# A change to a kernel

A Trainium2 kernel in raw Bass. Each change is traced through the code before it is run; then its result is given, and at the end why.

## The inputs

From the reference program:

~~~python
D_MODEL = 1024
BATCH = 1
SEQ = 256
DEPTH = 2
DEC_BATCH = 8
DEC_SEQ = 8
PAST_LEN = 1024
PAGE_SIZE = 128
HEAD_DIM = 64
ATTN_W = D_MODEL // 2
N_Q_HEADS = ATTN_W // HEAD_DIM
N_KV_HEADS = N_Q_HEADS // 4
Q_GROUP = N_Q_HEADS // N_KV_HEADS
KV_W = N_KV_HEADS * HEAD_DIM
WINDOW = 128
BLOCK = 128
ROT_DIM = HEAD_DIM // 4
ROPE_THETA = 500000.0
SSM_W = D_MODEL - ATTN_W
SSM_GROUP_CH = 16
N_SSM_GROUPS = SSM_W // SSM_GROUP_CH
SSM_STATE = 64
DT_MIN = 1e-3
DT_MAX = 1e-1
MIX_W = ATTN_W + SSM_W
IN_W = ATTN_W + 2 * KV_W + ATTN_W + 2 * SSM_W
SPLIT_IDX = (ATTN_W, ATTN_W + KV_W, ATTN_W + 2 * KV_W, 2 * ATTN_W + 2 * KV_W,
             2 * ATTN_W + 2 * KV_W + SSM_W)
EPS = 1e-6
NEG_INF = -1e30
kernel_name = "hymba_swa_sink_s5_adaln_step"
~~~

The reference program's inputs, by name, type and shape:

~~~text
x_prompt: float32 [1, 256, 1024]
x_sample: float32 [8, 8, 1024]
cache_k: float32 [2, 8, 128, 2, 64]
cache_v: float32 [2, 8, 128, 2, 64]
state_ssm_re: float32 [2, 8, 32, 64]
state_ssm_im: float32 [2, 8, 32, 64]
c_prompt: float32 [1, 1024]
c_sample: float32 [8, 1024]
norm_g: float32 [2, 1024]
w_ada: float32 [2, 1024, 3072]
b_ada: float32 [2, 3072]
w_in: float32 [2, 1024, 2304]
attn_sinks: float32 [2, 8]
ssm_a_re: float32 [2, 32, 64]
ssm_a_im: float32 [2, 32, 64]
ssm_log_dt: float32 [2, 32]
ssm_b_re: float32 [2, 32, 64, 16]
ssm_b_im: float32 [2, 32, 64, 16]
ssm_c_re: float32 [2, 32, 16, 64]
ssm_c_im: float32 [2, 32, 16, 64]
ssm_d: float32 [2, 32, 16]
w_glu: float32 [2, 512, 512]
b_glu: float32 [2, 512]
w_out: float32 [2, 1024, 1024]
final_g: float32 [1024]
~~~

## The kernel

This version passes the check below. Parts that the changes do not touch are left out, as marked.

~~~python
from contextlib import ExitStack
import numpy as np
import concourse.bass as bass
from concourse import mybir
from concourse.alu_op_type import AluOpType as ALU
F32 = mybir.dt.float32
F32R = mybir.dt.float32r
ACT = mybir.ActivationFunctionType
AX = mybir.AxisListType
P = 128
D = 1024
KT = D // P
DEPTH = 2
SEQ = 256
# ... lines 15 to 17 left out
TOK = SEQ + NS
J = TOK // T
JP = SEQ // T
PAD = 16
NPAIR = 2 * J + PAD
HD = 64
NQ = 4
KV = 2
WIN = 128
COL_K, COL_V, COL_ZA, COL_U, COL_ZS = 512, 640, 768, 1280, 1792
NI = 16
GC = 16
NST = 64
G = 2 * NI
MT = 4
# ... lines 33 to 35 left out
CT = 1 + NB
# ... lines 37 to 53 left out
AROW = 32
# ... lines 55 to 58 left out
QUADS = ((("q1", 1, 0), ("za0", 1, 1), ("za2", 0, 4), ("zs0", 1, 2), ("zs3", 0, 5), ("out3", 1, 3)),
         (("za2", 1, 4), ("zs3", 1, 5)))
QUAD_LOADS = ({"q1": 0, "za2": 1, "zs0": 2, "zs3": 3, "glu1": 4, "out5": 5}, {"za0": 0, "glu1": 1})
EARLY = (["ss0", "ss1", "u0", "u1"], ["u2", "u3", "u0", "u1"])
EARLY_AT = "out3"
CACHES_AT = "q1"
SKEW_AT = (["zs1"] * T,
           ["za1", "za1", "za2", "za2", "za3", "za3", "zs0", "zs0"])
GATES_AT = (8, 12)
HL = 2
def chunk_units(x):
    return [f"ss{4 * x + n}" if x < 4 else f"gate{4 * x - 16 + n}" for n in range(4)]
# ... lines 71 to 77 left out
PROJ_LAYER = ([f"u{m}" for m in range(4)] + [f"q{m}" for m in range(4)] + ["k", "v"]
              + [f"za{m}" for m in range(4)] + [f"zs{m}" for m in range(4)]
              + [f"glu{m}" for m in range(4)] + [f"out{m}" for m in range(8)])
LAST_PROJ_JOBS = ["yT4", "yT5"]
LAST_JOBS = ["yT0", "yT1", "yT2", "rmsF", "yT3"]
# ... lines 83 to 89 stand in the diff
def work_jobs():
# ... lines 91 to 101 stand in the diff
        jobs += [(l, x) for x in (("kcT0", "kcT1", "rope3", "rope4", "vT", "K0") if l == 0 else
                                  ("kcT0", "kcT1", "K0", "rope3", "rope4", "vT"))]
        if ahead:
            jobs.append((l + 1, "at1"))
        jobs += [(l, x) for x in ("ktok", "sc00", "sc01", *[f"y{n}" for n in range(4)],
                                  "sc10", "sc11", "sc12", "sc13", "ss0", "ss1", "at4", "state")]
        if ahead:
            jobs.append((l + 1, "at2"))
        jobs += [(l, x) for x in ("PT0", "PT1", "PT2", "PT3", "at5", "PT4", "PT5", "PTc", "PTn", "pv0", "pv1", "pvs")]
        if ahead:
            jobs.append((l + 1, "at3"))
    return jobs + [(DEPTH, job) for job in LAST_JOBS]
def constants():
# ... lines 115 to 121 left out
    for kv in range(KV):
# ... lines 123 to 141 left out
class Ring:
    def __init__(self, banks, filled, emptied, jobs):
        self.banks, self.n = banks, len(banks)
        self._filled, self._emptied = filled, emptied
        self.place = {job: q for q, job in enumerate(jobs)}
# ... lines 147 to 149 left out
    def bank(self, l, job):
        return self.banks[self._at(l, job)[0]]
# ... lines 152 to 154 left out
    def ready(self, l, job):
        b, k = self._at(l, job)
        return self._filled[b], k + 1
    def taken(self, l, job):
        b, k = self._at(l, job)
        return self._emptied[b], k + 1
    def filled(self, l, job):
        return self._filled[self._at(l, job)[0]]
    def emptied(self, l, job):
        return self._emptied[self._at(l, job)[0]]
class Steps:
    def __init__(self, eng, sem):
        self.eng, self.sem, self.n = eng, sem, 0
    def add(self, ins):
        self.n += 1
        ins.then_inc(self.sem, 1)
    def wait(self):
        self.eng.wait_ge(self.sem, self.n)
    def restart(self):
        if self.n:
            self.wait()
# ... lines 176 to 197 left out
def build(nc, a, out):
    ctx = ExitStack()
    with ctx:
        def sb(name, shape, dt=F32):
            return ctx.enter_context(nc.sbuf_tensor(name, shape, dt))
        def sem(name):
            return ctx.enter_context(nc.semaphore(name))
# ... lines 205 to 238 left out
        WB = R2[:, :].rearrange("p (n r i q) -> p n r i q", n=4, r=2, i=4)
# ... lines 240 to 244 left out
        h0 = R3[:, 1024:1024 + 2 * P].rearrange("p (r q) -> p r q", r=2)
# ... lines 246 to 268 left out
        stage = hn[:, :, :].rearrange("p a b -> p (a b)")[:, 0:4 * P].rearrange("p (n q) -> p n q", n=4)
        ga = sb("ga", [P, MT, TOK])
        gs = sb("gs", [P, MT, TOK])
# ... lines 272 to 278 left out
        epsb = sb("epsb", [P, 1])
        warm = sb("warm", [P, 1])
        sm = sb("sm", [P, 3, 5, 8])
# ... lines 282 to 334 left out
        kv_stored, state_stored, cache_copied, y_stored = (sem(n) for n in
                                                            ("kv_stored", "state_stored", "cache_copied", "y_stored"))
# ... lines 337 to 339 left out
        work = Ring(banks[3:8], [sem(f"work_filled{b}") for b in range(5)],
                    [sem(f"work_emptied{b}") for b in range(5)], work_jobs())
        def normed_at(l, k):
            return (norm_done, l * (KT - 1) + k + 1) if k < KT - 1 else work.taken(l, "rb")
# ... lines 344 to 349 stand in the diff
        ssm_exp = sem("ssm_exp")
        ssm_val = sem("ssm_val")
        ssm_ready = sem("ssm_ready")
        x_ready = sem("x_ready")
# ... lines 354 to 363 left out
        max_ready, p_exp, p_ready = sem("max_ready"), sem("p_exp"), sem("p_ready")
# ... lines 365 to 371 left out
        def _(sp):
# ... lines 373 to 375 left out
            def load(l, unit):
# ... lines 377 to 382 left out
                if kind in ("ss", "gate"):
                    sp.dma_start(dst.rearrange("p (k c) -> p k c", k=2), ada_rows(l, kind, m)).then_inc(landed, 16)
                elif kind in ("q", "za"):
                    for kv in reversed(range(KV)):
                        c0 = (0 if kind == "q" else COL_ZA) + kv * NQ * HD + m * HD
                        src = a["w_in"][l, :, c0:c0 + HD].rearrange("(k p) c -> p k c", p=P)
                        sp.dma_start(tiles[:, :, kv * HD:(kv + 1) * HD], src).then_inc(landed, 16)
# ... lines 390 to 393 left out
                elif kind == "glu":
                    src = a["w_glu"][l, :, m * 2 * P:(m + 1) * 2 * P].rearrange("(k p) c -> p k c", p=P)
                    sp.dma_start(dst.rearrange("p (k c) -> p k c", k=MT), src).then_inc(landed, 16)
                else:
                    for kv in range(KV):
                        r0 = kv * NQ * HD
                        src = a["w_out"][l, r0:r0 + NQ * HD, m * P:(m + 1) * P].rearrange("(k p) c -> p k c", p=HD)
                        sp.dma_start(tiles[kv * HD:(kv + 1) * HD, 0:MT, :], src).then_inc(landed, 16)
                    src = a["w_out"][l, MT * P:, m * P:(m + 1) * P].rearrange("(k p) c -> p k c", p=P)
                    sp.dma_start(tiles[:, MT:KT, :], src).then_inc(landed, 16)
            def caches(l):
                own = slice(l, l + 1)
# ... lines 406 to 408 left out
                for r, name in enumerate(("state_ssm_re", "state_ssm_im")):
                    src = a[name][own].rearrange("o b (i h) p -> (o b i) (h p)", h=2)
                    sp.dma_start(h0[:, r, :], src).then_inc(h0_in, 16)
# ... lines 412 to 415 left out
            def skew(l, s):
                if s == 0:
                    sp.wait_ge(zeros_set, 4)
                    sp.wait_ge(*work.taken(l, "K0"))
# ... lines 420 to 438 left out
            def y_turns(l):
                for n in range(4):
                    sp.wait_ge(*work.taken(l, f"y{n}"))
                for t in range(1, T, 2):
                    sp.dma_start(y_dram[:, :, t, :].rearrange("g c j -> c g j"), Ysb[t * GC:(t + 1) * GC])\
                        .then_inc(y_out, 16)
                sp.wait_ge(y_out, (l + 1) * 128)
                sp.wait_ge(skew_in, (l + 1) * 2 * T * 16)
# ... lines 447 to 452 stand in the diff
                    .then_inc(vcache_in, 16)
            sp.dma_start(crow[0:1, :], a["c_prompt"]).then_inc(cond_in, 16)
            sp.dma_start(crow[1:CT, :], a["c_sample"]).then_inc(cond_in, 16)
            for name, r0, r1 in (("norm_g", R_G, R_BADA), ("b_ada", R_BADA, R_BGLU), ("b_glu", R_BGLU, R_D)):
# ... lines 457 to 475 left out
            load(0, "u1")
# ... lines 477 to 488 left out
            for own, unit in UNITS[14:]:
# ... lines 490 to 496 left out
                if unit == "k":
                    u_turns(l)
                if unit in QUAD_LOADS[l]:
                    load_quad(l, QUAD_LOADS[l][unit])
# ... lines 501 to 512 stand in the diff
                return nc.tensor.matmul(out_, lhsT, rhs, start=start, stop=stop, skip_group_check=free)
            pe.wait_ge(const_in, 16)
            pe.wait_ge(silu_r, 1)
            b = work.bank(0, "cT")
            for k in range(KT):
# ... lines 518 to 535 left out
            def turn_inputs_B():
                pe.wait_ge(b_in, 16 * 2)
                for n in range(2):
                    b = proj.bank(0, f"BT{n}")
                    for c in range(8):
                        src = Braw[:, n * 8 + c:2048:GC]
                        ins = nc.tensor.transpose(b[:, c * 64:(c + 1) * 64], src, ident[0:64, 0:64])
# ... lines 543 to 552 left out
            def turn_sinks():
# ... lines 554 to 556 left out
                mm(b[:, 0:DEPTH * KV], sel, sinkc, True, True).then_inc(sinks_turned, 1)
            def sum_squares(l, job, layers):
# ... lines 559 to 562 left out
                for rows, tile, t0 in ((slice(0, P), 0, 0), (slice(0, P), 1, P), (slice(0, NS), 2, SEQ),
                                       (slice(NS, P), 2, SEQ)):
                    o, toks = work.bank(l, job)[rows, tile:tile + 1], slice(t0, t0 + rows.stop - rows.start)
# ... lines 566 to 568 left out
            def spread_root(l):
                pe.wait_ge(rstd_done, l + 1)
                pe.wait_ge(*work.room(l, "rb"))
                for tile, rows in enumerate((P, P, NS)):
                    ins = mm(work.bank(l, "rb")[:, tile * P:tile * P + rows],
                             rstd[0:rows, 0, tile:tile + 1].to_broadcast([rows, P]), ident[0:rows, 0:rows], True, True)
                ins.then_inc(work.filled(l, "rb"), 1)
            def modulation(l, unit):
# ... lines 577 to 581 left out
                src = place(l, unit)
# ... lines 583 to 588 left out
            def turn_modulation(l, x):
                pe.wait_ge(*ada.taken(l, f"am{x}"))
# ... lines 591 to 613 left out
            def project_two(l, jobs, tiles):
                first = tiles[0] == 0
                for job, k in [(job, k) for k in tiles for job in jobs] if first else \
# ... lines 617 to 620 left out
                    if first or job == jobs[0]:
                        pe.wait_ge(h_ready, l * KT + k + 1)
                    ins = split_passes(proj.bank(l, job)[:, 0:TOK], job, k, slice(k * P, (k + 1) * P), k,
# ... lines 624 to 626 left out
            def rope(l, n):
# ... lines 628 to 631 left out
                pe.wait_ge(*proj.taken(l, f"q{n}" if n < 4 else "k"))
                mm(work.bank(l, job)[:, 0:TOK], rot, qraw[:, n % 2, :], True, True).then_inc(work.filled(l, job), 1)
            def turn_B(l, n):
                job, r, q = f"WB{n}", n % 2, n // 2
                pe.wait_ge(*work.room(l, job))
                pe.wait_ge(wb_ready, l * 8 + n + 1)
                b = work.bank(l, job)
                for i in range(4):
                    ins = nc.tensor.transpose(b[:, i * P:(i + 1) * P], WB[:, q, r, i, :], ident)
                ins.then_inc(work.filled(l, job), 1)
            def values(l):
                pe.wait_ge(*proj.taken(l, "v"))
# ... lines 644 to 648 left out
            for l in range(DEPTH):
                if l == 0:
                    pe.wait_ge(*work.taken(0, "cT"))
                    for m in range(4):
                        modulation(0, f"ss{m}")
                    sum_squares(0, "rms", 1)
# ... lines 655 to 663 left out
                    project_two(0, ("u0", "u1"), range(4))
                    for m in range(12, 16):
                        modulation(0, f"ss{m}")
                        if m == 13:
                            turn_modulation(0, 2)
                    turn_modulation(0, 3)
                    project_two(0, ("u0", "u1"), range(4, KT))
# ... lines 671 to 679 stand in the diff
                    turn_B(l, n)
                for m in range(2, 4):
                    project(l, f"u{m}")
                for n in TURNED_AFTER[l].get("u3", ()):
                    turn_B(l, n)
                for m in range(4):
# ... lines 686 to 689 left out
                    for n in TURNED_AFTER[l].get(f"q{m}", ()):
                        turn_B(l, n)
                    if m == 2:
                        pe.wait_ge(h0_in, l * 32 + 32)
                        pe.wait_ge(*work.room(l, "h0"))
                        for r in range(2):
                            ins = nc.tensor.transpose(work.bank(l, "h0")[:, r * P:(r + 1) * P], h0[:, r, :], ident)
                        ins.then_inc(work.filled(l, "h0"), 1)
# ... lines 698 to 700 left out
                for n in range(8):
                    job, r, q = f"S{n}", n % 2, n // 2
                    pe.wait_ge(*work.room(l, job))
                    pe.wait_ge(*work.taken(l, f"WB{n}"))
                    for i in range(4):
                        g = 2 * (4 * q + i)
                        ins = mm(work.bank(l, job)[:, i * NPAIR:(i + 1) * NPAIR], WB[:, q, r, i, :],
# ... lines 708 to 742 left out
                pe.wait_ge(*work.taken(l, "rope4"))
# ... lines 744 to 794 left out
                for kv in range(KV):
# ... lines 796 to 798 left out
                    pe.wait_ge(*work.taken(l, "kcT0"))
                    pe.wait_ge(*work.taken(l, "kcT1"))
# ... lines 801 to 810 left out
                pe.wait_ge(*work.room(l, "state"))
# ... lines 812 to 818 left out
                ins.then_inc(work.filled(l, "state"), 1)
                pe.wait_ge(*work.taken(l, "vT"))
# ... lines 821 to 825 left out
                def turn_probabilities(tiles):
                    for n in tiles:
# ... lines 828 to 830 left out
                        for i in range(NQ):
                            src = P0[:, kv, i, :] if n < 2 else P1[:, kv, i, (n // 2 - 1) * P:(n // 2) * P]
# ... lines 833 to 861 left out
                for job, parts in (("pv0", ((0, 0),)), ("pv1", ((1, 0), (2, 1)))):
                    pe.wait_ge(*work.room(l, job))
                    for n, _ in parts:
                        for kv in range(KV):
                            pe.wait_ge(*work.taken(l, f"PT{2 * n + kv}"))
# ... lines 867 to 872 left out
                pe.wait_ge(*work.taken(l, "PTc"))
                pe.wait_ge(*work.taken(l, "PTn"))
# ... lines 875 to 919 left out
        def _(act):
# ... lines 921 to 927 left out
            def first_rows(tiles):
                for k in tiles:
                    act.wait_ge(*work.ready(0, f"xT{k}"))
                    fn(xT[:, k, :], work.bank(0, f"xT{k}")[:, 0:TOK], ACT.Copy).then_inc(work.emptied(0, f"xT{k}"), 1)
                    act.wait_ge(*work.taken(0, f"xT{k}"))
# ... lines 933 to 935 left out
            def inputs_B():
                for n in range(2):
                    act.wait_ge(*proj.ready(0, f"BT{n}"))
                    src = proj.bank(0, f"BT{n}")[:, :].rearrange("p (c w) -> p w c", c=8)
                    for r in range(2):
                        dst = Bsb[:, :, r, :, n * 8:(n + 1) * 8]
                        ins = fn(dst, src[:, r * W:(r + 1) * W, :].rearrange("p (l i) c -> p l i c", l=DEPTH), ACT.Copy)
                        if r == 1:
                            ins.then_inc(proj.emptied(0, f"BT{n}"), 1)
                        else:
                            step.add(ins)
            def inputs_C():
                for n in range(4):
                    l, r = n // 2, n % 2
                    act.wait_ge(*work.ready(0, f"CT{n}"))
                    for h in range(2):
                        rows = slice(h * NST, (h + 1) * NST)
                        src = work.bank(0, f"CT{n}")[rows, :].rearrange("p (i h c) -> p i h c", h=2, c=GC)[:, :, h, :]
                        ins = fn(Csb[rows, l, r], src, ACT.Copy, scale=(-1.0 if r else 1.0))
                        if h == 1:
                            ins.then_inc(work.emptied(0, f"CT{n}"), 1)
                        else:
                            step.add(ins)
                step.wait()
# ... lines 960 to 965 left out
            fn(zz[:, 3, :], rowsT[:, P + 2 * W:P + 3 * W], ACT.Exp).then_inc(ssm_val, 1)
            act.wait_ge(ssm_exp, 2)
            fn(zz[:, 6, :], zz[:, 4, :], ACT.Exp).then_inc(ssm_val, 1)
            def hi_part(l, n):
                unit = DENSE[n]
                act.wait_ge(loaded_of(l, unit), loads_at(l, unit))
                if n >= HL or l:
                    before, old = (l, DENSE[n - HL]) if n >= HL else (l - 1, DENSE[n - HL])
                    if old.startswith("glu"):
                        act.wait_ge(*proj.ready(before, f"glu{2 * int(old[3:]) + 1}"))
                    else:
                        act.wait_ge(*proj.ready(before, old))
                fn(w_hi[:, n % HL, :], place(l, unit), ACT.Copy).then_inc(hi_done, 1)
            def root(l, job):
                act.wait_ge(*work.ready(l, job))
                fn(rstd[:, 0, 0:3], work.bank(l, job)[:, 0:3], ACT.Sqrt, bias=epsb[:, 0:1]).then_inc(rstd_raw, 1)
            act.wait_ge(mean_set, 3)
            def modulation_rows(l, x):
                unit = f"ss{4 * x + 3}" if x < 4 else f"gate{4 * x - 13}"
# ... lines 985 to 988 left out
                    act.wait_ge(*work.ready(before, f"at{job[2:]}"))
                fn(arow_of(l, x), ada.bank(l, f"am{x}")[:, :], ACT.Copy).then_inc(ada.emptied(l, f"am{x}"), 1)
            def fetch_table():
                step.add(fn(warm[:, 0:1], epsb[:, 0:1], ACT.Sqrt))
# ... lines 993 to 998 stand in the diff
                    ssm_sines()
                    modulation_rows(0, 1)
# ... lines 1001 to 1018 stand in the diff
                        if k >= 2:
                            act.wait_ge(h_ready, l * KT + k - 1)
                        fn(hf[:, k % 2, 0:SEQ], xn(k)[:, 0:SEQ], ACT.Identity,
                           scale=mod[:, KT + k, 0:1], bias=mod[:, k, 0:1]).then_inc(hp_done, 1)
                    for k in (pair, pair + 1):
                        act.wait_ge(hs_done, l * KT + k + 1)
                        act.wait_ge(hp_done, l * KT + k + 1)
                        fn(h_hi[:, k, :], hf[:, k % 2, :], ACT.Copy).then_inc(hhi_done, 1)
                for m in range(4):
                    act.wait_ge(*proj.ready(l, f"u{m}"))
                    fn(u_sb[:, m], proj.bank(l, f"u{m}")[:, 0:TOK].rearrange("p (j t) -> p t j", t=T), ACT.Copy)\
                        .then_inc(proj.emptied(l, f"u{m}"), 1)
                    hi_part(l, m + 2)
                    act.wait_ge(*proj.taken(l, f"u{m}"))
                    act.dma_start(u_dram[m * 8:(m + 1) * 8].rearrange("g c t j -> (g c) (t j)"),
                                  u_sb[:, m].rearrange("p t j -> p (t j)")).then_inc(u_out, 16)
                    if (l, m) == (0, 1):
# ... lines 1036 to 1038 left out
                        for h in range(2):
                            rows = slice(h * NST, (h + 1) * NST)
                            fn(Bblk[rows, :, :, h, :], Bbar[rows], ACT.Copy).then_inc(blocks_set, 1)
                    for n in TURNED_AFTER[l].get(f"u{m}", ()):
                        turned_B(n)
                def raw_rows(n, job):
                    act.wait_ge(*proj.ready(l, job))
                    if n >= 2:
                        act.wait_ge(*work.taken(l, f"rope{n - 2}"))
                    fn(qraw[:, n % 2, :], proj.bank(l, job)[:, 0:TOK], ACT.Copy).then_inc(proj.emptied(l, job), 1)
                for m in range(4):
# ... lines 1050 to 1052 left out
                    hi_part(l, 6 + m)
                    for n in TURNED_AFTER[l].get(f"q{m}", ()):
                        turned_B(n)
# ... lines 1056 to 1060 left out
                for n in range(8):
                    job, r, q = f"S{n}", n % 2, n // 2
                    act.wait_ge(*work.ready(l, job))
                    for h in range(2):
                        rows = slice(h * NST, (h + 1) * NST)
                        src = work.bank(l, job)[rows, 0:4 * NPAIR].rearrange(
                            "p (i x) -> p i x", i=4)[:, :, h * J:(h + 1) * J]
                        ins = fn(Ssb[rows, r, 4 * q:4 * q + 4, :], src, ACT.Copy)
                        if h == 1:
                            ins.then_inc(work.emptied(l, job), 1)
                        else:
                            step.add(ins)
                for n in range(2):
                    act.wait_ge(*work.ready(l, f"kcT{n}"))
                    fn(kcT[:, 4 * n:4 * n + 4, :], work.bank(l, f"kcT{n}")[:, :].rearrange("p (b w) -> p b w", b=4),
                       ACT.Copy).then_inc(work.emptied(l, f"kcT{n}"), 1)
                def kernel_rows():
                        act.wait_ge(*work.ready(l, "K0"))
                        for q in range(4):
                            ins = fn(Ksb[0:2 * GC, 4 * q:4 * q + 4, :],
                                     work.bank(l, "K0")[q * 2 * GC:(q + 1) * 2 * GC, :].rearrange("p (n x) -> p n x", n=4),
                                     ACT.Copy)
                            if q == 3:
                                ins.then_inc(work.emptied(l, "K0"), 1)
                            else:
                                step.add(ins)
                        step.wait()
# ... lines 1088 to 1090 left out
                hi_part(l, 10)
                raw_rows(5, "v")
                hi_part(l, 11)
                act.wait_ge(*work.ready(l, "vT"))
                step.add(fn(vtok[:, 0:2, :], work.bank(l, "vT")[:, 0:2 * P].rearrange("p (n q) -> p n q", n=2), ACT.Copy))
                fn(vtok[0:NS, 2, :], work.bank(l, "vT")[0:NS, 2 * P:3 * P], ACT.Copy).then_inc(work.emptied(l, "vT"), 1)
                def gate(n, job):
                    act.wait_ge(*proj.ready(l, job))
                    if n >= 2:
                        before = f"za{n - 2}" if n - 2 < 4 else f"zs{n - 6}"
                        act.wait_ge(*proj.taken(l, before))
                    fn(ez[:, n % 2, :], proj.bank(l, job)[:, 0:TOK], ACT.Tanh, scale=0.5).then_inc(gate_tanh, 1)
                own = slice(l, l + 1)
                for m in range(2):
                    gate(m, f"za{m}")
                    if m == 0 and l + 1 < DEPTH:
                        modulation_rows(l + 1, 1)
                    hi_part(l, 12 + m)
# ... lines 1109 to 1111 left out
                step.add(fn(ktok[:, 0, :], work.bank(l, "ktok")[:, 0:P], ACT.Copy))
                fn(ktok[0:NS, 1, :], work.bank(l, "ktok")[0:NS, P:2 * P], ACT.Copy).then_inc(work.emptied(l, "ktok"), 1)
                step.wait()
                act.wait_ge(*work.taken(l, "ktok"))
                for prompt, sample, src, new in ((out[2], out[6], ktok, 1), (out[3], out[7], vtok, 2)):
                    act.dma_start(prompt[own].rearrange("o b w v d -> (o b w) (v d)"), src[:, new - 1, :])\
                        .then_inc(kv_stored, 16)
                    act.dma_start(sample[own, :, WIN - T:WIN].rearrange("o b t v d -> (o b) t (v d)"),
                                  src[0:NS, new, :]).then_inc(kv_stored, 16)
                for m in range(2, 4):
                    gate(m, f"za{m}")
# ... lines 1123 to 1137 stand in the diff
                    act.wait_ge(*work.ready(l, f"y{n}"))
                    src = work.bank(l, f"y{n}")[:, 0:4 * NPAIR].rearrange("p (q x) -> p q x", q=4)[:, :, 0:2 * J]
                    fn(Ysb[:, 8 * n:8 * n + 8, :].rearrange("p (q h) j -> p q (h j)", h=2), src, ACT.Copy).then_inc(work.emptied(l, f"y{n}"), 1)
                def gelu_square(m):
                    act.wait_ge(y1_ready, l * MT + m + 1)
                    if m >= 2:
                        act.wait_ge(yg_ready, l * MT + m - 1)
                    fn(ge[:, m % 2, :], ycp[:, m, :], ACT.Square).then_inc(y_sq, 1)
                def gelu_tanh(m):
                    act.wait_ge(y_arg, l * MT + m + 1)
                    fn(ge[:, m % 2, :], ge[:, m % 2, :], ACT.Tanh, scale=GELU_A * GELU_B).then_inc(y_tanh, 1)
                def gelu_hi(m):
                    act.wait_ge(yg_ready, l * MT + m + 1)
                    fn(h_hi[:, MT + m, :], yg[:, m, :], ACT.Copy, scale=0.5).then_inc(yghi, 1)
                def turned_probabilities(n):
                    act.wait_ge(*work.ready(l, f"PT{n}"))
                    fn(PT[:, n // 2, n % 2, :], work.bank(l, f"PT{n}")[:, :], ACT.Copy)\
                        .then_inc(work.emptied(l, f"PT{n}"), 1)
                for n in range(4):
                    act.wait_ge(*work.taken(l, f"y{n}"))
                for t in range(0, T, 2):
                    act.dma_start(y_dram[:, :, t, :].rearrange("g c j -> c g j"), Ysb[t * GC:(t + 1) * GC])\
# ... lines 1160 to 1194 stand in the diff
                act.wait_ge(state_stored, (l + 1) * 64)
                modulation_rows(l, 5)
                hi_part(l, 19)
                for n in range(4):
                    turned_probabilities(n)
                for pair in ((0, 1), (2, 3)):
                    for m in pair:
                        act.wait_ge(*proj.ready(l, f"glu{m}"))
                        if m < 2:
                            act.wait_ge(*proj.taken(l, f"zs{2 + m}"))
                        else:
                            act.wait_ge(gated, l * MT + m - 1)
                        fn(ez[:, m % 2, :], proj.bank(l, f"glu{m}")[:, 0:TOK], ACT.Tanh, scale=0.5,
                           bias=hbglu[:, l, m:m + 1]).then_inc(proj.emptied(l, f"glu{m}"), 1)
                    if pair[0] == 0:
                        hi_part(l, 20)
# ... lines 1211 to 1213 left out
                fn(PTc, work.bank(l, "PTc")[:, :].rearrange("p (v b q) -> p v b q", v=KV, b=2), ACT.Copy)\
                    .then_inc(work.emptied(l, "PTc"), 1)
                act.wait_ge(*work.ready(l, "PTn"))
                fn(PTn[0:NS], work.bank(l, "PTn")[0:NS, :].rearrange("p (v b q) -> p v b q", v=KV, b=2), ACT.Copy)\
                    .then_inc(work.emptied(l, "PTn"), 1)
                for m in range(MT):
                    act.wait_ge(gated, l * MT + m + 1)
                    fn(h_hi[:, MT + m, :], gs[:, m, :], ACT.Copy, scale=0.125).then_inc(mixhi, 1)
                hi_part(l, 21)
                for job, toks in (("pv0", slice(0, P)), ("pv1", slice(P, SEQ)), ("pvs", slice(SEQ, TOK))):
                    act.wait_ge(*work.taken(l, job))
                    fn(h_hi[:, 0:MT, toks], ga[:, :, toks], ACT.Copy, scale=0.5).then_inc(mixhi, 1)
                for m in range(8):
                    if m < 6:
                        hi_part(l, 22 + m)
                    elif m == 6 and l + 1 < DEPTH:
                        hi_part(l + 1, 0)
# ... lines 1231 to 1238 left out
                if l + 1 < DEPTH:
                    hi_part(l + 1, 1)
                act.wait_ge(kv_stored, (l + 1) * 64)
                step.wait()
# ... lines 1243 to 1245 left out
            for half in range(2):
                cols = slice(half * 512, (half + 1) * 512)
                for tile in range(3):
                    n, rows = 3 * half + tile, P if tile < 2 else NS
                    if n % 2 == 0:
                        ring = output_ring(n)
                        act.wait_ge(*ring.ready(DEPTH, f"yT{n}"))
                        fn(ybuf[0:rows, tile, cols], ring.bank(DEPTH, f"yT{n}")[0:rows, :], ACT.Copy,
                           scale=rstd[0:rows, 0, tile:tile + 1]).then_inc(ring.emptied(DEPTH, f"yT{n}"), 1)
                for n in range(3 * half, 3 * half + 3):
                    act.wait_ge(*output_ring(n).taken(DEPTH, f"yT{n}"))
# ... lines 1257 to 1261 left out
        def _(dve):
# ... lines 1263 to 1265 left out
            def own(ins):
                step.add(ins)
                step.wait()
            v.memset(mean[:, :], 1.0 / D).then_inc(mean_set, 1)
            v.memset(epsb[:, :], EPS).then_inc(mean_set, 1)
# ... lines 1271 to 1279 left out
            ts(cT[:, :, 0:CT], work.bank(0, "cT")[:, 0:KT * CT].rearrange("p (k c) -> p k c", c=CT), 0.5, None, ALU.mult)\
                .then_inc(work.emptied(0, "cT"), 1)
            dve.wait_ge(*work.ready(0, "rowsT"))
            step.add(cp(rowsT[:, 0:R_END], work.bank(0, "rowsT")[:, 0:R_END]))
            cp(rowsT[:, P:P + 3 * W], work.bank(0, "rowsT")[:, P:P + 3 * W]).then_inc(work.emptied(0, "rowsT"), 1)
            step.wait()
            dve.wait_ge(*work.taken(0, "rowsT"))
# ... lines 1287 to 1299 left out
            dve.wait_ge(*work.taken(0, "rowsT"))
            step.wait()
# ... lines 1302 to 1321 left out
            def newton(n):
# ... lines 1323 to 1327 left out
                stt(t, work.bank(l, job)[:, 0:3], EPS, t, ALU.add, ALU.mult).then_inc(work.emptied(l, job), 1)
                dve.wait_ge(*work.taken(l, job))
                stt(r, t, 1.5, y, ALU.add, ALU.mult).then_inc(rstd_done, 1)
            def lo_part(l, n):
                unit = DENSE[n]
                dve.wait_ge(hi_done, l * len(DENSE) + n + 1)
                tt(w_lo[:, n % HL, :], place(l, unit), w_hi[:, n % HL, :].bitcast(F32), ALU.subtract)\
                    .then_inc(used_of(l, unit), 1)
# ... lines 1336 to 1339 left out
            def modulation_of(l, x):
                c = (ADA_SS + ADA_GATE)[x]
                dst = mod[:, 4 * c:4 * c + 4, :]
                dve.wait_ge(*work.ready(l, f"at{x}"))
                src = work.bank(l, f"at{x}")[:, :].rearrange("p (q j c) -> p q c j", j=4, c=AROW)[:, :, 0:CT, :]
                v.tensor_reduce(dst, src, AX.X, ALU.add).then_inc(work.emptied(l, f"at{x}"), 1)
                dve.wait_ge(*work.taken(l, f"at{x}"))
                bias = small[:, l, S_BADA + 4 * c:S_BADA + 4 * c + 4].unsqueeze(2).to_broadcast([P, 4, CT])
                if c in (2, 3):
                    own(tt(dst, dst, bias, ALU.add))
                    g = small[:, l, S_G + 4 * (c - 2):S_G + 4 * (c - 1)].unsqueeze(2).to_broadcast([P, 4, CT])
                    stt(dst, dst, 1.0, g, ALU.add, ALU.mult).then_inc(mod_ready, 1)
                else:
                    tt(dst, dst, bias, ALU.add).then_inc(mod_ready, 1)
            def powers():
# ... lines 1355 to 1394 left out
                step.wait()
                cp(zz[:, 0, 0:1], zz[:, 0, 1:2]).then_inc(ssm_ready, 1)
                dve.wait_ge(ssm_ready, 1)
            def inputs_scaled():
                dve.wait_ge(*proj.taken(0, "BT1"))
# ... lines 1400 to 1424 left out
            def outputs_summed():
                for n in range(4):
                    dve.wait_ge(*work.taken(0, f"CT{n}"))
# ... lines 1428 to 1449 left out
            step.wait()
            own(ts(hbglu[:, :, :], small[:, :, S_BGLU:S_BGLU + MT], 0.5, None, ALU.mult))
            for l in range(DEPTH):
                step.restart()
                cur = small[:, l, :]
                def normed(tiles):
                    for k in tiles:
                        tt(xn(k), xT[:, k, :], work.bank(l, "rb")[:, 0:TOK], ALU.mult)\
                            .then_inc(norm_done if k < KT - 1 else work.emptied(l, "rb"), 1)
# ... lines 1459 to 1461 left out
                dve.wait_ge(*work.ready(l, "rb"))
# ... lines 1463 to 1470 left out
                for pair in range(0, KT, 2):
# ... lines 1472 to 1478 left out
                    dve.wait_ge(mod_ready, (2 if pair < 4 else 4) if l == 0 else l * 6 + 4)
# ... lines 1480 to 1484 left out
                    step.wait()
# ... lines 1486 to 1492 left out
                if l == 0:
# ... lines 1494 to 1499 left out
                    cp(small[:, :, S_SINKS:S_SINKS + KV],
                       ada.bank(0, "sinks")[:, 0:DEPTH * KV].rearrange("p (l s) -> p l s", l=DEPTH))\
                        .then_inc(ada.emptied(0, "sinks"), 1)
# ... lines 1503 to 1507 left out
                def rope(n):
                    job = f"rope{n}"
                    if n:
                        dve.wait_ge(*work.taken(l, f"rope{n - 1}"))
                    dve.wait_ge(*proj.taken(l, f"q{n}" if n < 4 else "k"))
# ... lines 1513 to 1515 left out
                    if n < 4:
                        step.add(tt(qT[:, n, :], rt[:, 0, 0:SEQ], rt[:, 1, 0:SEQ], ALU.add))
                        tt(qs[:, :, n, :], samples(rt[:, 0, :]), samples(rt[:, 1, :]), ALU.add)\
                            .then_inc(work.emptied(l, job), 1)
                    else:
                        tt(kT[:, :], rt[:, 0, :], rt[:, 1, :], ALU.add).then_inc(work.emptied(l, job), 1)
                lo_part(l, 6)
                for m in range(3):
                    if m < 2:
                        lo_part(l, 7 + m)
                    else:
                        dve.wait_ge(*work.ready(l, "h0"))
                        cp(Hst[:, :, :, JP:J], work.bank(l, "h0")[:, 0:2 * P].rearrange(
                            "p (r b i) -> p r i b", r=2, b=NB)).then_inc(work.emptied(l, "h0"), 1)
# ... lines 1530 to 1540 left out
                dve.wait_ge(*work.taken(l, "h0"))
                dve.wait_ge(*work.taken(l, "S7"))
                step.wait()
# ... lines 1544 to 1555 left out
                def silu(n, job, dst):
                    dve.wait_ge(gate_tanh, l * 8 + n + 1)
                    stt(dst, ez[:, n % 2, :], 1.0, proj.bank(l, job)[:, 0:TOK], ALU.add, ALU.mult).then_inc(proj.emptied(l, job), 1)
# ... lines 1559 to 1564 left out
                for k in range(1, JP // 2):
# ... lines 1566 to 1569 left out
                    step.wait()
# ... lines 1571 to 1593 left out
                if l + 1 < DEPTH:
                    modulation_of(l + 1, 1)
                for n in (2, 3):
                    silu(n, f"za{n}", ga[:, n, :])
                    lo_part(l, 12 + n)
                def masked(job, dst, mask, n):
                    dve.wait_ge(*work.ready(l, job))
                    src = work.bank(l, job)[:, 0:n * dst.shape[2]].rearrange("p (i k) -> p i k", i=n)
                    tt(dst, src, mask, ALU.add).then_inc(work.emptied(l, job), 1)
                def maximum(g):
                    buf, n = ((P0, NQ), (P1, NQ), (Ps, 2))[g]
                    job = ("sc01", "sc13", "ss1")[g]
                    dve.wait_ge(*work.taken(l, job))
                    x = KV * n
                    sink = (cur[:, S_SINKP:S_SINKP + 8] if g < 2
                            else cur[:, S_SINKS:S_SINKS + KV].unsqueeze(2).to_broadcast([P, KV, 2]))
                    s = [sm[:, g, q, 0:x] if g < 2 else sm[:, g, q, 0:x].rearrange("p (v b) -> p v b", v=KV)
                         for q in range(5)]
                    own(v.tensor_reduce(sm[:, g, 0, 0:x].rearrange("p (v i) -> p v i", v=KV), buf, AX.X, ALU.max))
# ... lines 1613 to 1615 left out
                def normalize(g):
                    buf, n = ((P0, NQ), (P1, NQ), (Ps, 2))[g]
                    x = KV * n
                    dve.wait_ge(p_exp, l * 3 + g + 1)
                    own(tt(sm[:, g, 2, 0:x], sm[:, g, 2, 0:x], sm[:, g, 3, 0:x], ALU.add))
                    own(v.reciprocal(sm[:, g, 4, 0:x], sm[:, g, 2, 0:x]))
                    r = sm[:, g, 4, 0:x].rearrange("p (v i) -> p v i", v=KV).unsqueeze(3)\
                        .to_broadcast([P, KV, n, buf.shape[3]])
                    tt(buf, buf, r, ALU.mult).then_inc(p_ready, 1)
                dve.wait_ge(fin_ready, l + 1)
                for kv in range(KV):
# ... lines 1627 to 1632 left out
                for kv in range(KV):
# ... lines 1634 to 1639 left out
                    stt(e, e, 1.0 / GELU_A, ycp[:, m, :], ALU.add, ALU.mult).then_inc(y_arg, 1)
                def gelu_product(m):
                    dve.wait_ge(y_tanh, l * MT + m + 1)
                    stt(yg[:, m, :], ge[:, m % 2, :], 1.0, ycp[:, m, :], ALU.add, ALU.mult).then_inc(yg_ready, 1)
                def gelu_lo(m):
# ... lines 1645 to 1661 stand in the diff
                gelu_product(0)
# ... lines 1663 to 1681 stand in the diff
                        dve.wait_ge(*proj.taken(l, f"glu{m}"))
                        own(stt(e, e, 1.0, yg[:, m, :], ALU.add, ALU.mult))
                        dst = gs[:, m, :].rearrange("p (j t) -> p t j", t=T)
# ... lines 1685 to 1690 stand in the diff
                        .then_inc(mix_ready, 1)
                heads = (("pv0", slice(0, P)), ("pv1", slice(P, SEQ)), ("pvs", slice(SEQ, TOK)))
                for job, toks in heads:
                    dve.wait_ge(*work.ready(l, job))
                    if job != "pvs":
                        tt(ga[:, :, toks], work.bank(l, job)[:, :].rearrange("p (i q) -> p i q", i=NQ), ga[:, :, toks],
                           ALU.mult).then_inc(work.emptied(l, job), 1)
                    else:
                        g4 = ga[:, :, toks].rearrange("p i (b t) -> p i b t", b=NB)
                        tt(g4, work.bank(l, job)[:, 0:NS * NQ].rearrange("p (b i t) -> p i b t", b=NB, i=NQ), g4,
                           ALU.mult).then_inc(work.emptied(l, job), 1)
                lo_part(l, 21)
                for n, (job, toks) in enumerate(heads):
                    dve.wait_ge(*work.taken(l, job))
# ... lines 1705 to 1708 left out
                for m in range(8):
# ... lines 1710 to 1716 left out
                    tt(rt[:, 0, 0:NS].rearrange("p (b t) -> p b t", b=NB), samples(b[:, 0:TOK]),
                       per_sample(2 * KT + m), ALU.mult).then_inc(proj.emptied(l, job), 1)
                    dve.wait_ge(*proj.taken(l, job))
                    tt(xT[:, m, SEQ:TOK], xT[:, m, SEQ:TOK], rt[:, 0, 0:NS], ALU.add).then_inc(x_ready, 1)
                    if m < 6:
                        lo_part(l, 22 + m)
                    elif m == 6 and l + 1 < DEPTH:
                        lo_part(l + 1, 0)
                    if m == 5 and l + 1 < DEPTH:
                        modulation_of(l + 1, 3)
                    if m:
                        add_square(m - 1, (l + 1) * KT + m)
                if l + 1 < DEPTH:
                    lo_part(l + 1, 1)
# ... lines 1731 to 1733 left out
            for n in (1, 3, 5):
# ... lines 1735 to 1737 left out
                ts(ybuf[0:rows, tile, half * 512:(half + 1) * 512], ring.bank(DEPTH, f"yT{n}")[0:rows, :],
                   rstd[0:rows, 0, tile:tile + 1], None, ALU.mult).then_inc(ring.emptied(DEPTH, f"yT{n}"), 1)
        @block.gpsimd
        def _(pool):
            step = Steps(pool, pool_step)
            tt = nc.gpsimd.tensor_tensor
            def own(ins):
                step.add(ins)
                step.wait()
# ... lines 1747 to 1757 left out
            def prepare(l):
# ... lines 1759 to 1782 left out
                step.wait()
# ... lines 1784 to 1845 left out
~~~

## The check

Each version is built for the chip and then run in the instruction-level simulator with its race detector on. The run must end, and the outputs must be finite and agree with the reference within bounds. A version can fail by a data race, a semaphore race, a deadlock, NaN or inf, wrong values, a read of memory that it has not written, or a refusal by the build. The simulator fills memory that was never written with NaN and refuses most reads of bytes that still belong to an earlier tile.

## Change 1, to the kernel above

~~~diff
--- before.py
+++ after.py
@@ -83,7 +83,7 @@
 AM_JOBS = [(0, f"am{x}") for x in range(4)] + [(own, f"am{x}") for own, x in CHUNKS]
 ADA_JOBS = AM_JOBS[:4] + [(0, "sinks")] + AM_JOBS[4:]
 TURNED_AFTER = ({"u3": (0, 1, 2, 3), "q0": (4, 5), "q1": (6,), "q2": (7,)},
-                {"rms": (0, 1, 2, 3), "u1": (4, 5), "q1": (6,), "q2": (7,)})
+                {"out7": (0, 1), "rms": (2, 3), "rb": (4, 5), "u1": (6, 7)})
 def proj_jobs():
     return ([(0, "BT0"), (0, "BT1")] + [(l, job) for l in range(DEPTH) for job in PROJ_LAYER]
             + [(DEPTH, job) for job in LAST_PROJ_JOBS])
@@ -91,11 +91,14 @@
     jobs = [(0, "cT")] + [(0, f"xT{k}") for k in range(4)] + [(0, "rowsT")] + [(0, f"xT{k}") for k in range(4, KT)]
     for l in range(DEPTH):
         ahead = l + 1 < DEPTH
-        jobs += [(l, "rms"), (l, "rb")]
         if l == 0:
+            jobs += [(l, "rms"), (l, "rb")]
             jobs += [(0, f"at{x}") for x in range(4)] + [(0, f"CT{n}") for n in range(4)]
-        jobs += [(l, x) for x in ("WB0", "WB1", "WB2", "WB3", "WB4", "WB5", "rope0", "WB6", "rope1", "WB7", "h0",
-                                  "rope2")]
+            jobs += [(l, x) for x in ("WB0", "WB1", "WB2", "WB3", "WB4", "WB5", "rope0", "WB6", "rope1", "WB7", "h0",
+                                      "rope2")]
+        else:
+            jobs += [(l, x) for x in ("WB0", "WB1", "rms", "WB2", "WB3", "rb", "WB4", "WB5", "WB6", "WB7", "rope0",
+                                      "rope1", "h0", "rope2")]
         if ahead:
             jobs.append((l + 1, "at0"))
         jobs += [(l, f"S{n}") for n in range(8)]
@@ -344,6 +347,7 @@
         def output_ring(n):
             return proj if f"yT{n}" in LAST_PROJ_JOBS else work
         dve_step, act_step, pool_step = sem("dve_step"), sem("act_step"), sem("pool_step")
+        staged = sem("staged")
         silu_c, silu_r = sem("silu_c"), sem("silu_r")
         sinks_in = sem("sinks_in")
         ldt_wide = sem("ldt_wide")
@@ -447,6 +451,15 @@
                 for m in range(MT):
                     sp.dma_start(ycp[:, m, :], y_dram[m * 8:(m + 1) * 8].rearrange("g c t j -> (g c) (t j)"))\
                         .then_inc(y_back, 16)
+            def states(l):
+                own = slice(l, l + 1)
+                sp.wait_ge(staged, l + 1)
+                sp.wait_ge(*work.taken(l, "state"))
+                for r in range(2):
+                    sp.dma_start(out[8 + r][own].rearrange("o b (i h) p -> (o b i) (h p)", h=2), stage[:, r, :])\
+                        .then_inc(state_stored, 16)
+                    sp.dma_start(out[4 + r][own].rearrange("o b (i h) p -> (o b i) (h p)", h=2), stage[0:NI, 2 + r, :])\
+                        .then_inc(state_stored, 16)
             def cached_values(l):
                 sp.wait_ge(*work.ready(l, "y3"))
                 sp.dma_start(vc, a["cache_v"][l:l + 1].rearrange("o b w v d -> w (o b) (v d)"))\
@@ -501,12 +514,14 @@
                 if unit == "zs3":
                     y_turns(l)
                     cached_values(l)
+                    states(l)
                 if unit == CACHES_AT:
                     caches(l)
                 for s in range(T):
                     if SKEW_AT[l][s] == unit:
                         skew(l, s)
             sp.wait_ge(cache_copied, DEPTH * 32)
+            sp.wait_ge(state_stored, DEPTH * 64)
         @block.tensor
         def _(pe):
             def mm(out_, lhsT, rhs, start, stop, free=False):
@@ -671,9 +686,13 @@
                     turn_inputs_C()
                     turn_sinks()
                 else:
+                    for n in TURNED_AFTER[l]["out7"]:
+                        turn_B(l, n)
                     sum_squares(l, "rms", l + 1)
+                    for n in TURNED_AFTER[l]["rms"]:
+                        turn_B(l, n)
                     spread_root(l)
-                    for n in TURNED_AFTER[l]["rms"]:
+                    for n in TURNED_AFTER[l]["rb"]:
                         turn_B(l, n)
                     project_two(l, ("u0", "u1"), range(KT))
                 for n in TURNED_AFTER[l].get("u1", ()):
@@ -993,6 +1012,13 @@
             fetch_table()
             for l in range(DEPTH):
                 step.restart()
+                def turned_B(n):
+                    act.wait_ge(*work.ready(l, f"WB{n}"))
+                    src = work.bank(l, f"WB{n}")[:, :].rearrange("p (i q) -> p i q", i=4)
+                    fn(WB[:, n // 2, n % 2], src, ACT.Copy)\
+                        .then_inc(work.emptied(l, f"WB{n}"), 1)
+                for n in TURNED_AFTER[l].get("out7", ()):
+                    turned_B(n)
                 root(l, "rms")
                 if l == 0:
                     modulation_rows(0, 0)
@@ -1001,18 +1027,12 @@
                     inputs_B()
                     hi_part(0, 0)
                     hi_part(0, 1)
-                def turned_B(n):
-                    act.wait_ge(*work.ready(l, f"WB{n}"))
-                    src = work.bank(l, f"WB{n}")[:, :].rearrange("p (i q) -> p i q", i=4)
-                    fn(WB[:, n // 2, n % 2], src, ACT.Copy)\
-                        .then_inc(work.emptied(l, f"WB{n}"), 1)
                 for pair in range(0, KT, 2):
                     if l == 0 and pair == 4:
                         modulation_rows(0, 2)
                         modulation_rows(0, 3)
-                    if pair < 6:
-                        for n in TURNED_AFTER[l].get("rms", ())[pair:pair + 2]:
-                            turned_B(n)
+                    for n in TURNED_AFTER[l].get({0: "rms", 2: "rb"}.get(pair), ()):
+                        turned_B(n)
                     act.wait_ge(mod_ready, (2 if pair < 4 else 4) if l == 0 else l * 6 + 4)
                     for k in (pair, pair + 1):
                         act.wait_ge(*normed_at(l, k))
@@ -1123,15 +1143,16 @@
                     hi_part(l, 12 + m)
                     if m == 2:
                         modulation_rows(l, 4)
-                def exponentials(g):
+                def exponentials(g, heads=range(KV)):
                     buf, n = ((P0, NQ), (P1, NQ), (Ps, 2))[g]
                     act.wait_ge(max_ready, l * 3 + g + 1)
-                    for v in range(KV):
+                    for v in heads:
                         for i in range(n):
                             x = v * n + i
                             fn(buf[:, v, i, :], buf[:, v, i, :], ACT.Exp, scale=SCALE, bias=sm[:, g, 1, x:x + 1],
                                accum_out=sm[:, g, 2, x:x + 1])
-                    fn(sm[:, g, 3, 0:KV * n], sm[:, g, 3, 0:KV * n], ACT.Exp).then_inc(p_exp, 1)
+                    if KV - 1 in heads:
+                        fn(sm[:, g, 3, 0:KV * n], sm[:, g, 3, 0:KV * n], ACT.Exp).then_inc(p_exp, 1)
                 exponentials(0)
                 act.wait_ge(fin_ready, l + 1)
                 for n in range(4):
@@ -1160,35 +1181,30 @@
                         .then_inc(y_out, 16)
                 act.wait_ge(*work.ready(l, "at4"))
                 act.wait_ge(*work.ready(l, "state"))
-                step.add(fn(stage[:, 0:2, :], work.bank(l, "state")[:, 0:2 * P].rearrange("p (r q) -> p r q", r=2), ACT.Copy))
+                fn(stage[:, 0:2, :], work.bank(l, "state")[:, 0:2 * P].rearrange("p (r q) -> p r q", r=2), ACT.Copy)\
+                    .then_inc(staged, 1)
                 fn(stage[0:NI, 2:4, :], work.bank(l, "state")[0:NI, 2 * P:4 * P].rearrange("p (r q) -> p r q", r=2),
                    ACT.Copy).then_inc(work.emptied(l, "state"), 1)
-                step.wait()
-                act.wait_ge(*work.taken(l, "state"))
-                for r in range(2):
-                    act.dma_start(out[8 + r][own].rearrange("o b (i h) p -> (o b i) (h p)", h=2), stage[:, r, :])\
-                        .then_inc(state_stored, 16)
-                    act.dma_start(out[4 + r][own].rearrange("o b (i h) p -> (o b i) (h p)", h=2), stage[0:NI, 2 + r, :])\
-                        .then_inc(state_stored, 16)
-                exponentials(1)
                 gate(4, "zs0")
                 hi_part(l, 16)
+                gelu_square(0)
+                gelu_square(1)
+                exponentials(1, (0,))
+                gelu_tanh(0)
+                gelu_tanh(1)
+                gate(5, "zs1")
+                hi_part(l, 17)
                 if l + 1 < DEPTH:
                     act.wait_ge(state_stored, (l + 1) * 64)
                     modulation_rows(l + 1, 2)
-                gelu_square(0)
-                gelu_square(1)
-                exponentials(2)
-                gate(5, "zs1")
-                hi_part(l, 17)
-                gelu_tanh(0)
-                gelu_tanh(1)
                 gelu_square(2)
                 gelu_square(3)
+                exponentials(1, (1,))
+                gelu_tanh(2)
+                gelu_tanh(3)
                 gate(6, "zs2")
                 hi_part(l, 18)
-                gelu_tanh(2)
-                gelu_tanh(3)
+                exponentials(2)
                 gate(7, "zs3")
                 for m in range(MT):
                     gelu_hi(m)
@@ -1645,17 +1661,17 @@
                     dve.wait_ge(yghi, l * MT + m + 1)
                     stt(h_lo[:, MT + m, :], yg[:, m, :], 0.5, h_hi[:, MT + m, :].bitcast(F32), ALU.mult,
                         ALU.subtract).then_inc(yglo, 1)
-                silu(4, "zs0", gs[:, 0, :])
-                lo_part(l, 16)
-                modulation_of(l, 4)
                 dve.wait_ge(y_back, (l + 1) * 64)
                 dve.wait_ge(kv_stored, (l + 1) * 64)
                 for m in range(MT):
                     stt(ycp[:, m, :], u_sb[:, m].rearrange("p t j -> p (t j)"), cur[:, S_D + m:S_D + m + 1],
                         ycp[:, m, :], ALU.mult, ALU.add).then_inc(y1_ready, 1)
+                silu(4, "zs0", gs[:, 0, :])
+                lo_part(l, 16)
                 dve.wait_ge(y1_ready, (l + 1) * MT)
                 gelu_argument(0)
                 gelu_argument(1)
+                modulation_of(l, 4)
                 normalize(0)
                 silu(5, "zs1", gs[:, 1, :])
                 lo_part(l, 17)
@@ -1663,19 +1679,18 @@
                 gelu_product(1)
                 gelu_argument(2)
                 gelu_argument(3)
-                normalize(1)
                 silu(6, "zs2", gs[:, 2, :])
                 lo_part(l, 18)
+                gelu_product(2)
+                gelu_product(3)
                 if l + 1 < DEPTH:
                     modulation_of(l + 1, 2)
-                gelu_product(2)
-                gelu_product(3)
+                normalize(1)
                 silu(7, "zs3", gs[:, 3, :])
                 for m in range(MT):
                     gelu_lo(m)
                 lo_part(l, 19)
                 normalize(2)
-                modulation_of(l, 5)
                 for pair in ((0, 1), (2, 3)):
                     for m in pair:
                         e = ez[:, m % 2, :]
@@ -1685,6 +1700,7 @@
                         tt(dst, dst, e.rearrange("p (t j) -> p t j", t=T), ALU.mult).then_inc(gated, 1)
                     if pair[0] == 0:
                         lo_part(l, 20)
+                        modulation_of(l, 5)
                 for m in range(MT):
                     dve.wait_ge(mixhi, l * 7 + 1 + m)
                     stt(h_lo[:, MT + m, :], gs[:, m, :], 0.125, h_hi[:, MT + m, :].bitcast(F32), ALU.mult, ALU.subtract)\
~~~

### Trace

1. Hunks in order.
 - `TURNED_AFTER[1]`: WB0–7 of layer 1 move to keys `out7`, `rms`, `rb`, `u1`.
 - `work_jobs`: layer 1's order in the five work banks becomes WB0 WB1 rms WB2 WB3 rb WB4–WB7 rope0 rope1 h0 rope2.
 - New semaphore `staged`.
 - New SP helper `states(l)`, four DMAs from `stage`, called at `zs3`. SP also gains a final wait on `state_stored`.
 - PE: layer 1 turns B before rms, between rms and rb, and after rb.
 - ACT: `turned_B` is defined earlier and called at the new points. `exponentials` takes `heads`. The state DMAs leave ACT. The tail (gates, gelu, exponentials, `modulation_rows(l + 1, 2)`) is reordered.
 - DVE: ycp sums go before silu 4; modulation 4, normalize(1) and modulation 5 go later; products 2 and 3 go earlier.

2. Does the ring order match PE's issue order in layer 1? PE runs `out7` (0,1), `sum_squares`, `rms` (2,3), `spread_root`, `rb` (4,5), `project_two`, then `u1` (6,7). Layer 0's list ends with pvs and (1,"at3"). The printed DVE reads at3 at m == 5 of the out loop, before layer 1. The list then reads WB0 WB1 rms WB2 WB3 rb WB4 WB5 WB6 WB7, which matches. WB6 and WB7 leave q1 and q2, so rope0, rope1, h0 (at m == 2), rope2 follow without them, in their former relative order. Layer 0 keeps its old list.

3. Can these rooms block? Number the banks from WB0 = 0: WB1 1, rms 2, WB2 3, WB3 4, rb 0, WB4 1, WB5 2, WB6 3, WB7 4, rope0 0.
 - rb needs WB0 taken: ACT's first action after `step.restart()` is `turned_B` for 0 and 1.
 - WB5 needs rms taken: DVE's newton does that, fed by `root(l, "rms")`, which follows only WB0 and WB1 on ACT.
 - WB6 needs WB2 taken, at ACT pair 0.
 - rope0 needs rb emptied by DVE's `normed`, before the q work.
 No cycle in these printed waits.

4. ACT side of the same change. `TURNED_AFTER[l].get({0: "rms", 2: "rb"}.get(pair), ())` yields (2,3) at pair 0, (4,5) at pair 2, and `.get(None, ())` empty at 4 and 6. Layer 0 has none of these keys, so it is empty there, and its u3/q0/q1/q2 calls remain. At pair 0, WB2 and WB3 are filled by PE before rb, so waiting for them ahead of the normed rows asks nothing of those rows. At pair 2, WB4 and WB5 come after `spread_root`, which needs `rstd_done`; DVE gives that without help from the ACT pairs. WB6 and WB7 are copied after u1's copy and after PE's `project_two`. All eight copied exactly once.

5. Is the WB source ready? `turn_B` waits `wb_ready >= l * 8 + n + 1`, so for layer 1 values 9 to 16. Bytes are guarded for each n. The in-place copy by ACT follows `work.ready`, so it comes after PE's read. The remaining question is whether Pool's `prepare(1)` waits on something that now comes later than the turn; those lines are left out.

6. `states(l)`: writer and reader. ACT's first copy of `stage[:, 0:2]` increments `staged`; the second, of `stage[0:NI, 2:4]`, increments `work.emptied(l, "state")`. SP waits `staged >= l + 1` and `work.taken(l, "state")`, so both writes are complete before the DMAs. Four DMAs of 16 give 64 per layer, agreeing with `(l + 1) * 64` and `DEPTH * 64`. The removed `step.wait()` covered only these copies, and the step count drops with it. Closed by `sp.wait_ge(*work.taken(l, "state"))`.

7. `stage` lies in `hn`; is it overwritten early? ACT still waits `state_stored` before `modulation_rows(l, 5)`, and in layer 0 before `modulation_rows(l + 1, 2)`. DVE's layer-1 use of hn comes after `modulation_of(0, 5)`, which needs that am5 row. Ordered, and each full count means landed data: the Trainium skill's DMA page says only the full 16 of a DMA shows its data landed.

8. Can SP block in `states`? It sits behind `y_turns` and `cached_values`, which already wait for y0–y3. Staging needs at4 and the state bank. ACT's `modulation_rows(l, 4)` precedes its y copies, so the am4 units were loaded before `y_turns` could pass. ACT stages before `gate(4)` and `hi_part(l, 16)`, so state cannot depend on the zs2 projection. glu0 (DENSE index 18) may be loaded after `states`, and `hi_part(l, 18)` comes after staging on ACT. `QUAD_LOADS` at zs3 is served before the `zs3` block. y_back is issued in `y_turns`, before `states`. No cycle here.

9. ACT against DVE, first half. ACT: gate4, hi16, sq0, sq1, exp1 head 0, tanh0, tanh1, gate5, hi17. DVE: y sums, silu4, lo16, arg0, arg1, mod4, normalize0, silu5, lo17, product0, product1.
 - sq0 needs `y1_ready`, given with y_back and kv_stored only, both issued earlier.
 - arg0 needs sq0. tanh0 needs arg0. gate5 uses the ez slot freed by za3. silu5 needs gate5. product0 needs tanh0.
 - The SP load of zs3 precedes y_back, and lo16 now follows y_back. lo15 remains earlier, and the first fourteen units load before the loop, so slot exhaustion would need a very short weight ring; its size is left out.

10. Second half. ACT: state_stored, modulation row (l+1,2), sq2, sq3, exp1 head 1, tanh2, tanh3, gate6, hi18, exp2, gate7. DVE: arg2, arg3, silu6, lo18, product2, product3, mod(l+1,2), normalize1, silu7. sq2 waits `yg_ready >= l*4 + 1`, after product0, so its `ge` slot is free. normalize1 waits `p_exp >= l*3 + 2`. Since the increment sits under `if KV - 1 in heads`, head 0 adds none and head 1 adds one. The count stays three per layer, in order 0, 1, 2. gate7 needs silu5; silu7 needs gate7. The printed streams interlock without a cycle.

11. Is head 0's accumulated sum complete when `p_exp` fires? It precedes head 1 on ACT, whose queue the Trainium skill calls strict FIFO, and the incrementing Exp is last. maximum(1) and maximum(2) are not among the moved lines, and the old exponentials(1) preceded gate4 and the old exponentials(2) gate5, so both are earlier on DVE.

12. Delays seen by PE.
 - am2 is now emptied after gate5, so a PE turn of at2 before zs1 would cycle.
 - normalize(1) now follows silu6, so PT2 before zs2 would cycle.
 - at5 is emptied after the glu pair 0. From at5, pv0 is five jobs later in the same bank, so pv0 before glu1 on PE would cycle.
 PE's printed text places pv0 after the left-out span that holds the probability turns; the position of glu, at2 and PT2 there is left out. Nothing printed shows any such cycle.

13. `mod_ready` order in layer 0's tail: before, 4, next 2, 5, next 3; after, the same. Every increment count stands. modulation 5 still precedes the out loop that reads `per_sample`.

14. Weighing. No race, wrong count or unwritten read appears. The riskiest new access is SP's read of `stage`, closed by the wait on `staged` with `work.taken(l, "state")`. The remaining exposure is a cycle through PE or Pool order in left-out lines, a deadlock if present. The forecast is a pass.

Verdict before the run: it passes the check (chance of passing: 77 in 100).

### Result

The version passed the check.

## Why change 1 passed

A near version deadlocked:

~~~text
DeadlockException: Deadlock detected!
simulate(): machine quiescent with 38 timeline(s) still parked — deadlock:
  core 0 I-1611: parked on SemWait { wait: SyncWait { sync_type: semaphore, id: 164, ant_name: Some("work_emptied2"), wait_mode: sem_ge_imm, wait_value: Some(13), wait_reg: None }, receive_overhead_ns: 29 }
  core 0 I-256: parked on SemWait { wait: SyncWait { sync_type: semaphore, id: 207, ant_name: Some("gated"), wait_mode: sem_ge_imm, wait_value: Some(4), wait_reg: None }, receive_overhead_ns: 0 }
[cut]
~~~

From that version to this one:

~~~diff
--- before.py
+++ after.py
@@ -454,5 +454,6 @@
             def states(l):
                 own = slice(l, l + 1)
-                sp.wait_ge(staged, (l + 1) * 2)
+                sp.wait_ge(staged, l + 1)
+                sp.wait_ge(*work.taken(l, "state"))
                 for r in range(2):
                     sp.dma_start(out[8 + r][own].rearrange("o b (i h) p -> (o b i) (h p)", h=2), stage[:, r, :])\
@@ -1184,7 +1185,5 @@
                     .then_inc(staged, 1)
                 fn(stage[0:NI, 2:4, :], work.bank(l, "state")[0:NI, 2 * P:4 * P].rearrange("p (r q) -> p r q", r=2),
-                   ACT.Copy).then_inc(staged, 1)
-                act.wait_ge(staged, (l + 1) * 2)
-                step.add(fn(warm[:, 0:1], epsb[:, 0:1], ACT.Copy))
+                   ACT.Copy).then_inc(work.emptied(l, "state"), 1)
                 gate(4, "zs0")
                 hi_part(l, 16)
~~~

The easiest place to break was the state bank once the stores that follow its drain left ACT for SP. Here the second copy of `stage` ends with `.then_inc(work.emptied(l, "state"), 1)`, and SP waits on `staged` and `work.taken(l, "state")`. Those waits cover the two writes of `stage`, and the increment frees the bank for PE.

The near version gave both increments to `staged`. SP could still read safely, but nothing counted the bank as emptied. Counting `work_jobs()` in layer 0 from 0, `state` is job 62: with five banks, bank 2, twelve uses before it. Its drain is therefore increment 13 of `work_emptied2`, exactly the value in the message. The next user of bank 2 is job 67, `PT3`, so PE's room wait there is the likely instruction I-1611; the message does not name it. The other parked wait, `gated` at 4, is layer 0's last gated product, likely held up behind PE.

The deciding rule comes from the code: each ring job must increment its bank's emptied semaphore once, because later waits count from the position in the job list. The passing version restores that increment. The layer 1 reorder keeps list and printed PE issue order alike.

On a chip. No chip run of this version is shown, and a pass in the simulator leaves that open.

The trace in hindsight. The forecast was right. Step 6 decided it: it names `work.emptied(l, "state")` on the second copy and the matching SP wait. It used the increment only to order the read of `stage`, without saying that PE needs it to reuse the bank. Step 6 is false in "The removed `step.wait()` covered only these copies": the second copy was not a step, so that wait covered the first copy and whatever steps preceded it; the second was covered by the removed `act.wait_ge(*work.taken(l, "state"))`. Steps 5, 9 and 12 left Pool's order, the weight ring's size and PE's order of glu, at2 and PT2 to left-out lines; the result settles that none deadlocks in the simulator.

To carry over. When a drain of a ring bank is moved or its semaphore changed, check that the job still increments that bank's emptied semaphore once, on its last read of the bank, on a later compute instruction or an explicit drain instruction of that engine, or behind a wait that covers that read, as well as that the new consumer of the copied data waits.
